# A change to a kernel

A Trainium2 kernel in raw Bass. Each change is traced through the code before it is run; then its result is given, and at the end why.

## The inputs

From the reference program:

~~~python
D_MODEL = 1024
BATCH = 1
SEQ = 1024
DEPTH = 1
GRID_W = 64
CTX_LEN = 256
D_MIX = D_MODEL
HG_WIDTH = D_MIX // 2
HG_HEAD_DIM = 128
HG_HEADS = HG_WIDTH // HG_HEAD_DIM
HG_EXPAND = 128
HG_KDIM = HG_HEADS * HG_EXPAND
POOL_WIDTH = D_MIX - HG_WIDTH
POOL_WINDOWS = (2, 4, 8, 16)
POOL_GROUP = POOL_WIDTH // len(POOL_WINDOWS)
IN_COLS = 2 * HG_KDIM + HG_KDIM + 2 * HG_WIDTH + POOL_WIDTH
CHUNK = 64
N_EXPERTS = 32
TOP_K = 4
D_FF = D_MODEL
SWIGLU_LIMIT = 7.0
SWIGLU_ALPHA = 1.702
MOE_BLOCK = 128
EPS = 1e-6
kernel_name = "hybrid_hgrn2_pool_moe_dit_block"
_drawn_inputs = setup_inputs
def setup_inputs(seed: int = 0) -> dict:
    key = jax.random.key(seed)
    ks = jax.random.split(key, 26)
    L, D, E, F = DEPTH, D_MODEL, N_EXPERTS, D_FF
    nrm = lambda k, s, sc: jax.random.normal(k, s, jnp.float32) * sc
    return {
        "x": nrm(ks[0], (BATCH, SEQ, D), 1.0),
        "c": nrm(ks[1], (BATCH, D), 1.0),
        "ctx": nrm(ks[2], (BATCH, CTX_LEN, D), 1.0),
        "c_ctx": nrm(ks[3], (D,), 1.0),
        "w_ada": nrm(ks[4], (L, D, 6 * D), 0.5 / math.sqrt(D)),
        "b_ada": nrm(ks[5], (L, 6 * D), 0.02),
        "g_pre_mix": 1.0 + nrm(ks[6], (L, D), 0.02),
        "g_post_mix": 1.0 + nrm(ks[7], (L, D), 0.02),
        "g_pre_ffn": 1.0 + nrm(ks[8], (L, D), 0.02),
        "g_post_ffn": 1.0 + nrm(ks[9], (L, D), 0.02),
        "w_in": nrm(ks[10], (L, D, IN_COLS), 1.0 / math.sqrt(D)),
        "w_out": nrm(ks[11], (L, D_MIX, D), 1.0 / math.sqrt(D_MIX)),
        "hgrn_lb_logits": nrm(ks[12], (L + 1, 2, HG_KDIM), 0.1),
        "hgrn_norm": 1.0 + nrm(ks[13], (L, HG_WIDTH), 0.02),
        "pool_w": nrm(ks[14], (L, len(POOL_WINDOWS), POOL_GROUP, POOL_GROUP), 1.0 / math.sqrt(POOL_GROUP)),
        "pool_scale": 1.0 + nrm(ks[15], (L, POOL_WIDTH), 0.1),
        "w_router": nrm(ks[16], (L, D, E), 1.0 / math.sqrt(D)),
        "b_router": nrm(ks[17], (L, E), 0.01),
        "w_gate": nrm(ks[18], (L, E, D, F), 1.0 / math.sqrt(D)),
        "b_gate": nrm(ks[19], (L, E, F), 0.01),
        "w_up": nrm(ks[20], (L, E, D, F), 1.0 / math.sqrt(D)),
        "b_up": nrm(ks[21], (L, E, F), 0.01),
        "w_down": nrm(ks[22], (L, E, F, D), 1.0 / math.sqrt(F)),
        "b_down": nrm(ks[23], (L, E, D), 0.01),
    }
def setup_inputs(seed=0):
    import zlib
    import numpy as np
    out = dict(_drawn_inputs(seed))
    spreads = {}
    factors = {'ctx': 6.955,
     'c_ctx': 8.0,
     'g_pre_mix': 3.838,
     'g_post_mix': 3.349,
     'g_post_ffn': 8.0,
     'hgrn_lb_logits': 8.0,
     'hgrn_norm': 5.713,
     'b_router': 3.001,
     'b_gate': 8.0,
     'b_up': 8.0,
     'b_down': 8.0}
    for name, (base, spread) in spreads.items():
        noise = np.random.default_rng([zlib.crc32(name.encode()), seed]).standard_normal(out[name].shape)
        drawn = base * np.exp(spread * noise) if base else spread * noise
        out[name] = __import__('jax').numpy.asarray(drawn.astype(out[name].dtype))
    for name, factor in factors.items():
        out[name] = (out[name] * factor).astype(out[name].dtype)
    return out
~~~

## The kernel

This version passes the check below. Parts that the changes do not touch are left out, as marked.

~~~python
import itertools
from contextlib import ExitStack
import concourse.bass as bass
from concourse import mybir
ALU = mybir.AluOpType
ACT = mybir.ActivationFunctionType
AX_X = mybir.AxisListType.X
F32 = mybir.dt.float32
BF16 = mybir.dt.bfloat16
U32 = mybir.dt.uint32
I32 = mybir.dt.int32
P = 128
# ... lines 13 to 16 left out
TOP_K = 4
# ... lines 18 to 25 left out
def hybrid_block_kernel(nc, x, c, ctx_tok, c_ctx, w_ada, b_ada, g_pre_mix, g_post_mix, g_pre_ffn,
                        g_post_ffn, w_in, w_out, lb_logits, hgrn_norm, pool_w, pool_scale, w_router,
                        b_router, w_gate, b_gate, w_up, b_up, w_down, b_down, out):
    SEQ, D = x.shape[1], x.shape[2]
    CTX = ctx_tok.shape[1]
    KT = D // P
    TL, TC = SEQ // P, CTX // P
    NT, TOK = TL + TC, SEQ + CTX
# ... lines 34 to 39 left out
    ITEMS = NE + TOP_K * SEQ // BLOCK - 1
# ... lines 41 to 44 left out
    with ExitStack() as st:
        def sem(name):
            return st.enter_context(nc.semaphore(name))
        def region(lo, hi):
            at = [16512 + int(lo * KIB)]
            def take(name, *shape, dt=F32, parts=P):
# ... lines 51 to 55 left out
                assert at[0] <= 16512 + hi * KIB, name
# ... lines 57 to 61 left out
        slot_dram = nc.dram_tensor("slot_rows", [P * ITEMS, 2], F32).ap()
        slot_rows = slot_dram.rearrange("(p i) c -> p (i c)", p=P)
# ... lines 64 to 127 left out
        w_route, top_v, top_f = r("w_route", TL, TOP_K), r("top_v", TL, 8), r("top_f", TL, 8)
# ... lines 129 to 152 left out
        slot_at_f, slot_at = r("slot_at_f", TL, TOP_K), r("slot_at", TL, TOP_K, dt=U32)
        slot_row = r("slot_row", TL, TOP_K, 2)
# ... lines 155 to 256 left out
        window.append(len(units))
        mixed(HEADS - 1)
        window.append(len(units))
        ada_before = [0]
        for u in units:
            ada_before.append(ada_before[-1] + (u[0] == "a"))
        def after_unit(*u):
            return [w[:len(u)] for w in units].index(u) + 1
        SLOTS = LEVELS + 6
        COST = {"f": 7.0, "q": 7.0, "u": 7.0, "v": 3.5, "a": 1.5, "p": 1.8, "t": 1.2}
        def shared(lo, hi, n):
            total = sum(COST[units[u][0]] for u in range(lo, hi))
            out, at, done = [], lo, 0.0
            for s in range(n):
                start = at
                while at < hi and (s == n - 1 or done < total * (s + 1) / n - 0.5):
                    done += COST[units[at][0]]
                    at += 1
                out.append(range(start, at))
            return out
        first_units, head_units = [], []
        for h in range(HEADS):
            lo, hi, mid = window[h], window[h + 1], by_levels[h]
            lo += 3
            first_units.append(range(lo - 3, lo))
            total = sum(COST[units[u][0]] for u in range(lo, hi))
            while sum(COST[units[u][0]] for u in range(lo, mid)) < total * LEVELS / SLOTS:
                mid += 1
            head_units.append(shared(lo, mid, LEVELS) + shared(mid, hi, SLOTS - LEVELS))
        SCAN = [[TL, TL + 1, *range(TL - 1)], [TL + 1, TL, *range(TL - 1, 0, -1)]]
        BATCHES = [(d, lo, min(lo + 4, TL + 1)) for d in range(2) for lo in range(0, TL + 1, 4)]
        BOXES = ((0, 1), (2, 3), (), ())
        def state_slot(n):
            return TL if n == 0 else n - 1
        XPARTS = ((0, 4, 0), (4, 4, 0), (TL, TC, 1))
        XGROUPS = [(k, t0, nt, s) for t0, nt, s in XPARTS for k in range(KT)]
        X_ACT = [*range(KT), *range(2 * KT, 3 * KT, 2)]
        X_DVE = [*range(KT, 2 * KT), *range(2 * KT + 1, 3 * KT, 2)]
        X_UNITS = (range(0, 2), range(2, 5), range(5, n_ada_first))
        ROOT_YX = len(XPARTS) + HEADS
        YX_BANK = (3, 1)
        FIN = ((0, 1), (1, 3), (3, 5), (5, 8))
        FIN_POOL = (2, 4, 6)
        vec_in, x_in, misc_in = sem("vec_in"), [sem(f"x_in{k}") for k in range(3)], sem("misc_in")
        ring_in = [sem(f"ring_in{s}") for s in range(len(ring))]
        consts, passed = sem("consts"), sem("passed")
        pool_chain, dve_chain, act_chain = sem("pool_chain"), sem("dve_chain"), sem("act_chain")
        vec_psum, vec_sb, cond_sig, cond_ready, lb_ready = (
            sem(n) for n in ("vec_psum", "vec_sb", "cond_sig", "cond_ready", "lb_ready"))
        lb_diff = sem("lb_diff")
        ada_psum, mod_ready = sem("ada_psum"), sem("mod_ready")
        sq_done, var_ready, root_ready = sem("sq_done"), sem("var_ready"), sem("root_ready")
        xn_ready = sem("xn_ready")
        xt0_psum, xt0_act, xt0_dve = sem("xt0_psum"), sem("xt0_act"), sem("xt0_dve")
        hx_act, hx_dve = sem("hx_act"), sem("hx_dve")
        proj_psum, proj_evac = sem("proj_psum"), sem("proj_evac")
        qk_ready, mix_keys, lev_psum, lev_put = (sem(n) for n in ("qk_ready", "mix_keys", "lev_psum", "lev_put"))
        diag_psum, diag_put = sem("diag_psum"), sem("diag_put")
        kT_psum, kT_ready, u_psum, state_ready = sem("kT_psum"), sem("kT_ready"), sem("u_psum"), sem("state_ready")
        o_psum, o_ready = sem("o_psum"), sem("o_ready")
        box_used = sem("box_used")
        gated = sem("gated")
        wo_in, x1_in, brow_in = sem("wo_in"), sem("x1_in"), sem("brow_in")
        diag_ready, zeros_set = sem("diag_ready"), sem("zeros_set")
        yx_psum, yx_used, xn2_ready, xt2_psum, xt2_ready = (
            sem(n) for n in ("yx_psum", "yx_used", "xn2_ready", "xt2_psum", "xt2_ready"))
        xn2_out, y_in = [sem(f"xn2_out{k}") for k in range(2)], [sem(f"y_in{t}") for t in range(TL)]
        logit_psum, pieces = sem("logit_psum"), sem("pieces")
        weighed, sum_inverse = sem("weighed"), sem("sum_inverse")
        top_diff, top_exp, mask_ready, cum_ready, pos_psum = (
            sem(n) for n in ("top_diff", "top_exp", "mask_ready", "cum_ready", "pos_psum"))
        diag_tab, tab_psum, tables, logit_read = (sem(n) for n in ("diag_tab", "tab_psum", "tables", "logit_read"))
        gu_in, dn_in = [[sem(f"{m}_in{k}") for k in range(KT)] for m in ("gu", "dn")]
        sel_ready, sel_psum, sel_read, gidx_ready, idx_ready, ids_ready = (
            sem(n) for n in ("sel_ready", "sel_psum", "sel_read", "gidx_ready", "idx_ready", "ids_ready"))
        xg_in, xT_psum, xT_ready = sem("xg_in"), sem("xT_psum"), sem("xT_ready")
        oh_ready, gu_used, gate_ready, gu_evac, sig_ready, h_ready = (
            sem(n) for n in ("oh_ready", "gu_used", "gate_ready", "gu_evac", "sig_ready", "h_ready"))
        hT_psum, hT_ready, d_used, yr_ready = sem("hT_psum"), sem("hT_ready"), sem("d_used"), sem("yr_ready")
        w_full_ready, wT_psum, wT_ready, y0_psum, y0_ready = (
# ... lines 337 to 344 stand in the diff
        W_GATE, W_UP, W_DOWN = (w[0].rearrange("e (k p) n -> e p k n", p=P) for w in (w_gate, w_up, w_down))
        Y0_LATE = range(TL - 3, TL)
        def y0_buffer(n):
            late = 2 * Y0_LATE[0]
            return (n % 4, n // 4) if n < late else (4 + (n - late) % 3, (n - late) // 3)
        def rows_begun(eng, bs):
            for b in bs:
                eng.wait_ge(y0_out[b], 16 * sum(y0_buffer(n)[0] == b for n in range(2 * TL)))
        def last_item(eng):
            return eng.value_load(int_n[0:1, 0:1], min_val=NE - 1, max_val=ITEMS - 1)
        def item_before_last(eng):
            return eng.value_load(int_n[0:1, 1:2], min_val=NE - 2, max_val=ITEMS - 2)
        def item_expert(eng, m):
            if isinstance(m, int) and m == 0:
                return 0
            return eng.value_load(int_e[0:1, bass.ds(m, 1)], min_val=0, max_val=NE - 1)
        def item_variant(eng, m):
            return eng.value_load(int_v[0:1, bass.ds(m, 1)], min_val=0, max_val=3)
        def item_second(eng, m):
            return eng.value_load(int_s[0:1, bass.ds(m, 1)], min_val=0, max_val=1)
        def last_item_of(eng, e):
            return eng.value_load(int_last[0:1, bass.ds(e, 1)], min_val=0, max_val=ITEMS - 1)
        def rows_of(w, e, k):
            return w[bass.ds(e, 1), :, k, :].rearrange("o p n -> p (o n)")
        def apart(eng):
            eng.sem_inc(passed, 1)
        def cols(w):
            return w[0].rearrange("(k p) n -> p k n", p=P)
        def chunk_is_used(eng, n):
            eng.wait_ge(proj_psum, chunks[n][1])
        block = st.enter_context(nc.Block())
        @block.sync
        def _(sp):
            def ring_load(n):
                at = 0
                for w, col, width in chunks[n][0]:
                    sp.dma_start(ring[homes[n]][:, :, at:at + width],
                                 cols(w)[:, :, col:col + width]).then_inc(ring_in[homes[n]], 16)
                    at += width
            for k, (t0, nt, _) in enumerate(XPARTS):
                src = x[0] if t0 < TL else ctx_tok[0]
                lo = t0 % TL * P
                sp.dma_start(x_all[:, t0:t0 + nt, :], src[lo:lo + nt * P, :].rearrange("(t p) d -> p t d", p=P)
                             ).then_inc(x_in[k], 16)
            for n in range(KT):
                ring_load(n)
            for n in range(KT, KT + 2):
                ring_load(n)
            sp.dma_start(wr_sb[:], w_router[0].rearrange("(k p) e -> p k e", p=P)).then_inc(misc_in, 16)
            sp.dma_start(br_sb[:], b_router).then_inc(misc_in, 16)
            sp.wait_ge(consts, 3)
            sp.dma_start(pw_sb[:], pool_w[0].rearrange("g c d -> c g d")).then_inc(misc_in, 16)
            for n in range(KT + 2, len(chunks)):
                chunk_is_used(sp, chunk_before(n))
                ring_load(n)
            sp.wait_ge(proj_psum, last_hx)
            for k in range(KT):
                sp.dma_start(wo_sb[:, k, :], w_out[0, k * P:(k + 1) * P, :]).then_inc(wo_in, 16)
            sp.wait_ge(qk_ready, 16 * (HEADS - 1) + 2)
            sp.wait_ge(diag_psum, 2 * HEADS)
            sp.wait_ge(box_used, NG)
            sp.dma_start(x1[:], x[0].rearrange("(t p) d -> p t d", p=P)).then_inc(x1_in, 16)
            sp.wait_ge(o_psum, 2 * HEADS)
            for part in range(3):
                for m, b in enumerate((b_gate, b_up)):
                    sp.dma_start(bias_rows[part * NE:(part + 1) * NE, m, :], b[0]).then_inc(brow_in, 16)
            sp.wait_ge(gated, 2 * HEADS)
            for k in range(KT):
                sp.dma_start(wgt[2][:, k, :], W_DOWN[0, :, k, :]).then_inc(dn_in[k], 16)
            for t in range(TL):
                sp.wait_ge(xn2_ready, t + 1)
                sp.dma_start(xn_dram[t * P:(t + 1) * P, :], xn_t[t % 2][:]).then_inc(xn2_out[t % 2], 16)
            sp.wait_ge(yx_psum, TL)
            for h in range(2):
                sp.dma_start(b_dn[h][:], b_down[0][:, h * HALF:(h + 1) * HALF]).then_inc(b_dn_in, 16)
            for k in range(KT):
                sp.dma_start(wgt[0][:, k, :], W_GATE[0, :, k, :]).then_inc(gu_in[k], 16)
                sp.dma_start(wgt[1][:, k, :], W_UP[0, :, k, :]).then_inc(gu_in[k], 16)
            sp.wait_ge(tables, 1)
            n_last = last_item(sp)
# ... lines 425 to 441 left out
        def _(pool):
# ... lines 443 to 504 left out
            for q in (3, 2, 1):
                link(G.affine_select(out=row_q[:], in_=row_q[:], compare_op=ALU.is_ge, fill=float(q - 1), base=-32 * q,
                                     pattern=[[0, 1]], channel_multiplier=1))
            for v in (1, 2):
                link(G.tensor_scalar(row_add[:, v, 0:1], row_q[:], 2.0, None, ALU.is_ge))
            for v in (0, 2):
                link(G.tensor_copy(row_add[:, v, 1:2], row_q[:]))
                link(G.iota(row_add[:, v, 2:3], pattern=[[0, 1]], base=4 * (SEQ + P) + 3, channel_multiplier=4,
                            allow_small_or_imprecise_dtypes=True))
                link(G.tensor_tensor(row_add[:, v, 2:3], row_add[:, v, 2:3], row_q[:], ALU.subtract))
            pool.sem_inc(consts, 1)
            pool.wait_ge(zeros_set, 1)
            pool.wait_ge(mod_ready, 1)
            for b in range(Y_ZERO):
                pool.dma_start(y_dram[SEQ + b * P:SEQ + (b + 1) * P, :], box[0][:, 0:D]).then_inc(y_added, 16)
            pool.dma_start(slot_rows, box[0][:, 0:2 * ITEMS]).then_inc(slots_begun, 16)
            pool.wait_ge(lev_put, 2 * HEADS * LEVELS)
            link(G.memset(slot_ids[:], 0.5))
            for v, which, width, base in ((0, 1, QUARTER_BLOCK, 0), (1, 0, HALF_BLOCK, 0), (2, 0, HALF_BLOCK, 0),
                                          (2, 1, QUARTER_BLOCK, HALF_BLOCK), (3, 0, BLOCK, 0)):
                link(G.iota(iota_b[:], pattern=[[0, BLOCK // width], [1, width]], base=base, channel_multiplier=0,
                            allow_small_or_imprecise_dtypes=True))
                link(G.tensor_copy(slot_ids[:, v, which * BLOCK:(which + 1) * BLOCK], iota_b[:]))
            pool.sem_inc(ids_ready, 1)
            R3 = slice(0, 3 * NE)
            pool.wait_ge(brow_in, 16 * 6)
            link(G.memset(bias_pc[:], 0.0))
            link(G.tensor_copy(bias_pc[R3], bias_rows[R3]))
            link(G.tensor_tensor(bias_rows[R3], bias_rows[R3], bias_pc[R3], ALU.subtract))
            link(G.tensor_copy(bias_pc[NE:2 * NE], bias_rows[NE:2 * NE]))
            link(G.tensor_copy(bias_pc[2 * NE:3 * NE], bias_rows[2 * NE:3 * NE]))
            link(G.tensor_tensor(bias_rows[2 * NE:3 * NE], bias_rows[2 * NE:3 * NE], bias_pc[2 * NE:3 * NE],
                                 ALU.subtract))
            G.tensor_copy(bias_pc[2 * NE:3 * NE], bias_rows[2 * NE:3 * NE]).then_inc(pieces, 1)
            def weigh(t):
                pool.wait_ge(sum_inverse, t - TL + 3)
                link(G.tensor_scalar(w_route[:, t, :], w_route[:, t, :], w_sum[:, t:t + 1], None, ALU.mult))
                link(G.tensor_scalar(w_full[:, t, :], iota_e[:], top_f[:, t, 0:1], w_route[:, t, 0:1], ALU.is_equal,
                                     ALU.mult))
                for j in range(1, TOP_K):
                    link(G.tensor_scalar(oh_j[:, t, :], iota_e[:], top_f[:, t, j:j + 1], w_route[:, t, j:j + 1],
                                         ALU.is_equal, ALU.mult))
                    last = G.tensor_tensor(w_full[:, t, :], w_full[:, t, :], oh_j[:, t, :], ALU.add)
                    if j < TOP_K - 1:
                        link(last)
                last.then_inc(w_full_ready, 1)
                pool.wait_ge(w_full_ready, t + 1)
                rest = w_full
                for piece in range(3):
                    part = rtab_bf[:, t, 3 + piece * NE:3 + (piece + 1) * NE]
                    link(G.tensor_copy(part, rest[:, t, :]))
                    if piece < 2:
                        link(G.tensor_tensor(rtab[:, t, :], rest[:, t, :], part, ALU.subtract))
                        rest = rtab
            for t in range(TL - 2, TL):
                weigh(t)
            pool.sem_inc(weighed, 1)
            for k in range(2):
                pool.wait_ge(xn2_out[k], 16 * TL // 2)
            pool.wait_ge(tables, 1)
            n_last = last_item(pool)
            def gather(m):
                pool.wait_ge(gidx_ready, m + 1)
                if not (isinstance(m, int) and m < 1):
                    pool.wait_ge(xT_psum, m * 2)
                apart(pool)
                G.indirect_dma_start(xg[:], None, xn_dram,
                                     bass.IndirectOffsetOnAxis(ap=gidx[:, 0:1], axis=0)).then_inc(xg_in, 16)
            def scatter(m):
                pool.wait_ge(y_added, m * 48 + 16 * Y_ZERO)
                pool.wait_ge(yr_ready, m + 1)
                pool.wait_ge(idx_ready, m + 1)
                apart(pool)
                G.tensor_copy(sidx_cur[:], sidx_tab[:, bass.ds(m, 1), :].rearrange("p o h -> p (o h)")
                              ).then_inc(sidx_copied, 1)
                pool.wait_ge(sidx_copied, m + 1)
                apart(pool)
                G.indirect_dma_start(y_halves, bass.IndirectOffsetOnAxis(ap=sidx_cur[:, 0:1], axis=0),
                                     yrow[:, 0:HALF], None, compute_op=ALU.add).then_inc(y_added, 16)
                for q in range(2):
# ... lines 585 to 595 stand in the diff
                link(G.tensor_scalar(out_[:], out_[:], float(a), None, ALU.is_equal))
# ... lines 597 to 607 stand in the diff
                               ).then_inc(slots_in, 16)
            for f, lo in ((2, HALF_BLOCK), (3, 0)):
                for j in range(4):
                    pool.dma_start(by_form[f][j * QUARTER_BLOCK:(j + 1) * QUARTER_BLOCK],
                                   slot_rows[lo:lo + QUARTER_BLOCK]).then_inc(slots_in, 16)
            pool.wait_ge(slots_in, 16 * 11)
            def where(v, w):
                return v[:].unsqueeze(2).to_broadcast([P, ITEMS, 2])
            link(G.tensor_tensor(by_form[0][:], by_form[0][:], where(in_whole, 2), ALU.mult))
            link(G.tensor_tensor(by_form[2][:], by_form[2][:], where(in_both, 2), ALU.mult))
            link(G.tensor_tensor(by_form[3][:], by_form[3][:], where(in_quarter, 2), ALU.mult))
            link(G.tensor_tensor(by_form[2][:], by_form[2][:], by_form[3][:], ALU.add))
            link(G.tensor_tensor(by_form[2][:], by_form[2][:], by_form[0][:], ALU.add))
            link(G.tensor_tensor(in_half[:], in_half[:], in_both[:], ALU.add))
            link(G.tensor_tensor(in_both[:], in_both[:], in_quarter[:], ALU.add))
            link(G.tensor_tensor(by_form[1][:], by_form[1][:], where(in_half, 2), ALU.mult))
            link(G.tensor_tensor(by_form[1][:], by_form[1][:], by_form[0][:], ALU.add))
            link(G.memset(gidx_tab[:], 0.0))
            for s, ps_ in enumerate((slice(0, HALF_BLOCK), slice(HALF_BLOCK, P))):
                link(G.tensor_scalar(set_rows[0][ps_], by_form[1 + s][ps_, :, 0], -1.0, 0.0, ALU.add, ALU.max))
            link(G.tensor_copy(gidx_tab[:, 0:ITEMS], set_rows[0][:]))
            pool.wait_ge(idx_ready, 4)
            late = slice(4, ITEMS)
            for s in range(2):
                rows_s, form = set_rows[s], by_form[1 + s]
                link(G.tensor_copy(w_tab[:, late, s], form[:, late, 1]))
                link(G.tensor_scalar(rows_s[:], form[:, :, 0], 0.0, spare[:, s:s + 1], ALU.is_equal, ALU.mult))
                link(G.tensor_tensor(form[:, :, 1], form[:, :, 0], rows_s[:], ALU.add))
                link(G.tensor_scalar(rows_s[:], form[:, :, 0], 0.0, -1.0, ALU.is_gt, ALU.mult))
                link(G.tensor_tensor(rows_s[:], form[:, :, 1], rows_s[:], ALU.add))
            a, b = by_form[0][:, :, 0], by_form[0][:, :, 1]
            link(G.tensor_scalar(a, in_half[:], row_add[:, 1, 0:1], None, ALU.mult))
            link(G.tensor_scalar(b, set_rows[0][:], 2.0, None, ALU.mult))
            link(G.tensor_tensor(a, a, b, ALU.add))
            link(G.tensor_copy(sidx_tab[:, late, 0], by_form[0][:, late, 0]))
            link(G.tensor_scalar(row_q[:], row_q[:], -2.0, None, ALU.add))
            link(G.tensor_scalar(a, in_both[:], row_q[:], 2.0, ALU.mult, ALU.add))
            link(G.tensor_scalar(b, set_rows[1][:], 4.0, None, ALU.mult))
            link(G.tensor_tensor(a, a, b, ALU.add))
            link(G.tensor_copy(sidx_tab[:, late, 1], by_form[0][:, late, 0]))
            link(G.tensor_scalar(b, b, 3.0, None, ALU.add))
            link(G.tensor_scalar(a, b, -1.0, row_add[:, 0, 2:3], ALU.mult, ALU.add))
            link(G.tensor_tensor(a, a, in_both[:], ALU.mult))
            link(G.tensor_tensor(a, a, b, ALU.add))
            link(G.tensor_copy(sidx_tab[:, late, 2], by_form[0][:, late, 0]))
            pool.sem_inc(idx_ready, ITEMS)
            def next_gather(m):
                pool.wait_ge(xT_psum, m * 2)
                apart(pool)
                G.tensor_copy(gidx[:], gidx_tab[:, bass.ds(m, 1)]).then_inc(gidx_copied, 1)
                pool.wait_ge(gidx_copied, m - 3)
                apart(pool)
                G.indirect_dma_start(xg[:], None, xn_dram,
                                     bass.IndirectOffsetOnAxis(ap=gidx[:, 0:1], axis=0)).then_inc(xg_in, 16)
            rows_begun(pool, range(len(y0_sb)))
            n_before = item_before_last(pool)
            with pool.Fori(0, n_before) as i:
                scatter(i)
                next_gather(i + 4)
            scatter(n_before)
            scatter(n_last)
            pool.wait_ge(xg_in, n_last * 16 + 48)
            for t in FIN_POOL:
                pool.wait_ge(fin_scaled, t + 1)
                G.tensor_tensor(x1[:, t, :], x1[:, t, :], y_all[:, t, :], ALU.add).then_inc(fin_pool, 1)
        @block.scalar
        def _(act):
            A = nc.scalar
            count = [0]
            def link(ins):
                count[0] += 1
                ins.then_inc(act_chain, 1)
                act.wait_ge(act_chain, count[0])
            def root(n, lo, hi):
                act.wait_ge(var_ready, n + 1)
                A.activation(rs_s[:, lo:hi], rs_v[:, lo:hi], ACT.Sqrt).then_inc(root_ready, 1)
            for row, n, src in ((V_BADA, 48, b_ada), (V_GPM, KT, g_pre_mix), (V_GQM, KT, g_post_mix),
                                (V_GPF, KT, g_pre_ffn), (V_GQF, KT, g_post_ffn), (V_C, KT, c),
                                (V_CC, KT, c_ctx), (V_NORM, HEADS, hgrn_norm), (V_SCALE, NG, pool_scale)):
                flat = src if len(src.shape) == 1 else src[0]
# ... lines 688 to 695 left out
            def evacuate(us):
                for ui in us:
# ... lines 698 to 714 left out
                    elif kind == "f":
# ... lines 716 to 718 left out
                        lo, hi = ((0, 512), (512, SEQ), (SEQ, TOK))[part]
                        A.activation(sig_f[d][:, lo:hi], b[:, 0:hi - lo], ACT.Sigmoid)
                        A.activation(sig_k[d][:, lo:hi], b[:, 0:hi - lo], ACT.Sigmoid, scale=-1.0
# ... lines 722 to 787 left out
            for h in range(HEADS):
# ... lines 789 to 796 left out
                for j, (d, lo, hi) in enumerate(BATCHES):
# ... lines 798 to 800 left out
                    A.copy(kT_sb[j % 2][:, 0:(hi - lo) * P], ps[:, 5, 0:(hi - lo) * P]).then_inc(kT_ready, 1)
# ... lines 802 to 880 left out
            def weighted_rows(m):
# ... lines 882 to 885 left out
                for s in range(2):
                    last = A.activation(yrow[:, s * HALF:(s + 1) * HALF], ps[:, 4 + s, :], ACT.Copy,
                                        scale=w_tab[:, bass.ds(m, 1), s:s + 1].rearrange("p o s -> p (o s)"))
# ... lines 889 to 909 left out
            for g, (lo, hi) in enumerate(FIN):
                for t in range(lo, hi):
# ... lines 912 to 914 left out
                root(ROOT_YX + 2 * TL + g, lo, hi)
        @block.vector
        def _(dve):
# ... lines 918 to 924 left out
            def rsqrt(n, lo, hi, width):
                n = n_root[0]
                n_root[0] += 1
                c_ = slice(lo, hi)
# ... lines 929 to 1000 left out
            def box_means(g):
                w = WINDOWS[g]
                dve.wait_ge(y_added, 16 * Y_ZERO)
                dve.wait_ge(slots_begun, 16)
# ... lines 1005 to 1045 left out
            for h in range(HEADS):
# ... lines 1047 to 1088 left out
                for j, (d, lo, hi) in enumerate(BATCHES):
                    dve.wait_ge(u_psum, 6 * h + j + 1)
                    for n in range(lo, hi):
# ... lines 1092 to 1100 left out
                        if n < hi - 1:
# ... lines 1102 to 1119 left out
            def choose(t):
# ... lines 1121 to 1127 left out
                for j in range(1, TOP_K):
# ... lines 1129 to 1137 left out
                V.tensor_scalar(w_route[:, t, :], top_v[:, t, 0:TOP_K], top_v[:, t, 0:1], None, ALU.subtract
                                ).then_inc(top_diff, 1)
            def weigh(t):
# ... lines 1141 to 1145 left out
                for j in range(1, TOP_K):
# ... lines 1147 to 1149 left out
                    if j < TOP_K - 1:
# ... lines 1151 to 1192 left out
            link(V.tensor_reduce(out=by_e[:, 1, :], in_=many[:], axis=AX_X, op=ALU.add))
# ... lines 1194 to 1204 left out
            link(V.tensor_reduce(out=tab_it[:, 0:1], in_=is_it[:], axis=AX_X, op=ALU.add))
# ... lines 1206 to 1209 left out
            link(V.tensor_reduce(out=of_it[:], in_=of_e[:], axis=AX_X, op=ALU.add))
# ... lines 1211 to 1233 left out
            def build_sel(m, lk):
                e = item_expert(dve, m)
                v = item_variant(dve, m)
                lk(V.tensor_scalar(posb[:], pos[:, :, bass.ds(e, 1)].rearrange("p t o -> p (t o)"),
                                   tab_b[:, bass.ds(m, 1)], None, ALU.subtract))
                V.tensor_tensor(sel[:], slot_ids[:, bass.ds(v, 1), :].to_broadcast([P, TL, 2 * BLOCK]),
                                posb[:].unsqueeze(2).to_broadcast([P, TL, 2 * BLOCK]), ALU.is_equal
                                ).then_inc(sel_ready, 1)
            def slots(m, lk, first=False):
# ... lines 1243 to 1249 left out
                def of_set(s, lo, hi):
                    return t3[:, bass.ds(second, 1) if s else slice(0, 1), lo:hi]
                V.tensor_reduce(out=tok_f[:, 0:1], in_=of_set(0, 0, 2).rearrange("p o r -> p (o r)"), axis=AX_X,
                                op=ALU.add)
                lk(V.tensor_reduce(out=tok_f[:, 1:2], in_=of_set(1, 0, 2).rearrange("p o r -> p (o r)"), axis=AX_X,
# ... lines 1255 to 1257 left out
                for s in range(2):
                    V.tensor_reduce(out=w_tab[:, bass.ds(m, 1), s:s + 1].rearrange("p o s -> p (o s)"),
                                    in_=of_set(s, 3, RW).rearrange("p o (a e) -> p e (o a)", a=3)[
                                        :, bass.ds(e, 1), :].rearrange("p o a -> p (o a)"), axis=AX_X, op=ALU.add)
# ... lines 1262 to 1269 left out
                for s, lo, hi in ((0, 0, 1), (1, 1, 3)):
                    last = V.scalar_tensor_tensor(out=sidx_tab[:, bass.ds(m, 1), lo:hi].rearrange("p o h -> p (o h)"),
                                                  in0=row_mul[:, bass.ds(v, 1), lo:hi].rearrange("p o h -> p (o h)"),
                                                  scalar=row_f[:, s:s + 1],
                                                  in1=row_add[:, bass.ds(v, 1), lo:hi].rearrange("p o h -> p (o h)"),
                                                  op0=ALU.mult, op1=ALU.add)
                last.then_inc(idx_ready, 1)
            def one_hot(out, m):
                return V.tensor_scalar(out[:], part_e[:].to_broadcast([P, P]), tab_e[:, bass.ds(m, 1)], None,
# ... lines 1279 to 1295 left out
            def find_slots():
# ... lines 1297 to 1311 left out
                for j in range(0, TOP_K, 2):
# ... lines 1313 to 1316 left out
                    link(V.tensor_reduce(out=slot_at_f[:, :, j:j + 2], in_=of_j[:], axis=AX_X, op=ALU.add))
                link(V.tensor_copy(slot_at[:], slot_at_f[:]))
                link(V.tensor_scalar(slot_at_f[:], slot_const[:, :, 0:1].to_broadcast([P, TL, TOP_K]), 1.0, None,
                                     ALU.add))
                V.tensor_tensor(slot_row[:, :, :, 0:1].rearrange("p t j o -> p t (j o)"), slot_at_f[:],
                                slot_const[:, :, 1:2].to_broadcast([P, TL, TOP_K]), ALU.add)
                dve.wait_ge(weighed, 1)
                V.tensor_copy(slot_row[:, :, :, 1:2].rearrange("p t j o -> p t (j o)"), w_route[:]
                              ).then_inc(slots_found, 1)
# ... lines 1326 to 1358 left out
            for g, (lo, hi) in enumerate(FIN):
                dve.wait_ge(fin_sq, hi)
                c_ = slice(lo, hi)
# ... lines 1362 to 1368 left out
                for t in range(lo, hi):
# ... lines 1370 to 1376 left out
        def _(pe):
# ... lines 1378 to 1393 left out
            def run(us):
                for ui in us:
# ... lines 1396 to 1429 left out
                    else:
                        for k in range(KT):
# ... lines 1432 to 1436 left out
                            elif kind == "f":
                                h, d, part = a[:3]
                                lo, hi = ((0, 512), (512, SEQ), (SEQ, TOK))[part]
                                last = T.matmul(b[:, 0:hi - lo], w[:, k, d * P:(d + 1) * P], hxT[:, k, lo:hi], **go)
# ... lines 1441 to 1468 left out
            def queries_of_level(at, w):
                return bass.AP(Q2, at, [[2 * SEQ, P], [2 * w, P // (2 * w)], [SEQ + w, 2], [1, w]])
            for h in range(HEADS):
# ... lines 1472 to 1494 left out
                for j, (d, lo, hi) in enumerate(BATCHES):
# ... lines 1496 to 1499 left out
                    for n in range(lo, hi):
# ... lines 1501 to 1510 left out
                    for n in range(lo, hi):
# ... lines 1512 to 1710 left out
            def small_down(m, parts):
                for k0, (_, N, bank) in itertools.product((0, KT // 2), parts):
                    C = N * D // P
                    for k in range(k0, k0 + KT // 2):
                        if bank == parts[0][2]:
                            pe.wait_ge(dn_in[k], m * 16 + 16)
                        at, kk = divmod(k, KT * N // P)
# ... lines 1718 to 1778 left out
~~~

## The check

Each version is built for the chip and then run in the instruction-level simulator with its race detector on. The run must end, and the outputs must be finite and agree with the reference within bounds. A version can fail by a data race, a semaphore race, a deadlock, NaN or inf, wrong values, a read of memory that it has not written, or a refusal by the build. The simulator fills memory that was never written with NaN and refuses most reads of bytes that still belong to an earlier tile. The race detector takes semaphore waits and drains, with what follows from them, as order. Queue order serves between TensorE's matmuls and transposes, except in the row-tile case below; on another engine it does not order a compute instruction's write after an earlier compute instruction's read, whatever the distance. It also counts as data races, when nothing orders them, two engines on one PSUM bank and 32-partition quadrant, reads included; two matmuls from different row tiles of one tiling mode into one bank and quadrant; and two Pool instructions in which different Q7 cores both read or both write the same 16 partitions, the cores being counted from each operand's start partition. A wait on an engine's compute instruction covers its earlier compute instructions. Most reads of SBUF or PSUM bytes last written under another tensor's name are refused, padding included.

## Change 1, to the kernel above

~~~diff
--- before.py
+++ after.py
@@ -337,8 +337,9 @@
             sem(n) for n in ("w_full_ready", "wT_psum", "wT_ready", "y0_psum", "y0_ready"))
         b_dn_in, y0_out = sem("b_dn_in"), [sem(f"y0_out{b}") for b in range(len(y0_sb))]
         sidx_copied, y_added = sem("sidx_copied"), sem("y_added")
-        slots_begun, slots_found, slots_put, slots_in, gidx_copied = (
-            sem(n) for n in ("slots_begun", "slots_found", "slots_put", "slots_in", "gidx_copied"))
+        slots_begun, slots_found, slots_in, gidx_copied = (
+            sem(n) for n in ("slots_begun", "slots_found", "slots_in", "gidx_copied"))
+        slots_put = [sem(f"slots_put{n}") for n in range(2)]
         fin_sq, fin_scaled, fin_dve, fin_pool, out_done = (
             sem(n) for n in ("fin_sq", "fin_scaled", "fin_dve", "fin_pool", "out_done"))
         Y_ZERO = 2
@@ -585,11 +586,13 @@
                     G.indirect_dma_start(y_quarters, bass.IndirectOffsetOnAxis(ap=sidx_cur[:, 1 + q:2 + q], axis=0),
                                          yrow[:, HALF + q * QUARTER:HALF + (q + 1) * QUARTER], None,
                                          compute_op=ALU.add).then_inc(y_added, 16)
-            def put_slots(ts):
-                for t in ts:
-                    for j in range(TOP_K):
-                        G.indirect_dma_start(slot_dram, bass.IndirectOffsetOnAxis(ap=slot_at[:, t, j:j + 1], axis=0),
-                                             slot_row[:, t, j, :], None).then_inc(slots_put, 16)
+            def put_slots(lo, hi):
+                for n in range(lo, hi):
+                    t, j = divmod(n, TOP_K)
+                    if n >= 2:
+                        pool.wait_ge(slots_put[n % 2], 16 * (n // 2))
+                    G.indirect_dma_start(slot_dram, bass.IndirectOffsetOnAxis(ap=slot_at[:, t, j:j + 1], axis=0),
+                                         slot_row[:, t, j, :], None).then_inc(slots_put[n % 2], 16)
             gather(0)
             for out_, a in ((in_whole, 3), (in_half, 1), (in_both, 2), (in_quarter, 0)):
                 link(G.tensor_copy(out_[:], int_v[:, 0:ITEMS]))
@@ -597,11 +600,14 @@
             gather(1)
             pool.wait_ge(slots_begun, 16)
             pool.wait_ge(slots_found, 1)
+            put_slots(0, 6)
             gather(2)
-            put_slots(range(TL))
+            put_slots(6, 24)
             gather(3)
+            put_slots(24, TL * TOP_K)
             pool.wait_ge(sel_psum, 4)
-            pool.wait_ge(slots_put, 16 * TL * TOP_K)
+            for p in slots_put:
+                pool.wait_ge(p, 16 * TL * TOP_K // 2)
             pool.dma_start(by_form[0][:], slot_rows).then_inc(slots_in, 16)
             for j in range(2):
                 pool.dma_start(by_form[1][j * HALF_BLOCK:(j + 1) * HALF_BLOCK], slot_rows[0:HALF_BLOCK]
~~~

### Trace

1. The diff, hunk by hunk.
- Hunk 1: the single semaphore `slots_put` becomes a list, `slots_put = [sem(f"slots_put{n}") for n in range(2)]`. The other four names keep their semaphores.
- Hunk 2: `put_slots(ts)` becomes `put_slots(lo, hi)`. It works over flat numbers n with `t, j = divmod(n, TOP_K)`, adds a wait from n = 2 on, and increments `slots_put[n % 2]`. It touches `slot_dram`, `slot_at`, `slot_row`.
- Hunk 3: the 32 puts, formerly all between `gather(2)` and `gather(3)`, are split as 0..5 before `gather(2)`, 6..23 between the gathers and 24..31 after `gather(3)`. The final wait becomes one wait per semaphore.

2. Hunk 1, the names. The tuple unpacking has four names on the left and four strings on the right. `slots_put0` and `slots_put1` are distinct names, and `sem` is the function defined at the top. The total grows by one semaphore. Counting the printed declarations gives about 140 with a short ring list. The Trainium skill's overview page gives 256 per NeuronCore. The lists `ring` and `y0_sb`, whose lengths size two of the semaphore lists, are left out, so the exact total cannot be formed, but one more is small growth. The printed uses of the old `slots_put` are the put and the final wait, and both are rewritten.

3. Hunk 2, index coverage. SEQ = 1024, so TL = 8, TOP_K = 4 and TL * TOP_K = 32.
- n = 0: t = 0, j = 0. n = 5: t = 1, j = 1. n = 23: t = 5, j = 3. n = 24: t = 6, j = 0. n = 31: t = 7, j = 3.
- The ranges 0..5, 6..23 and 24..31 cover each pair (t, j) once.

The operands `slot_at[:, t, j:j + 1]` and `slot_row[:, t, j, :]` are those of the removed body, with shapes [128, 1] and [128, 2]. No put is lost or doubled.

4. Hunk 2, the semaphore values by hand. Could a wait ask for an increment not yet issued?
- n = 0, 1: no wait; they increment semaphores 0 and 1.
- n = 2: waits semaphore 0 at 16, which put 0 alone supplies. n = 3: semaphore 1 at 16, from put 1.
- n = 6, the first of the second call: semaphore 0 at 48, from puts 0, 2, 4, all issued in the first call.
- n = 24: semaphore 0 at 192, from the twelve even puts 0..22.
- n = 31: semaphore 1 at 240, from the fifteen odd puts 1..29.

Each threshold equals the sum of the increments issued earlier on that semaphore. A wait therefore needs only DMAs already started, and those depend on nothing later in the Pool stream.

5. Can a threshold be met by the wrong increments? The DMA page of the Trainium skill warns that two DMAs in flight on one semaphore can meet a wait early, since a later DMA's engine completions fill the count. Put n here is issued only after every earlier put of its parity has reached its full count. Hence at most one DMA is in flight per semaphore, and the two that may be in flight together, n - 1 and n, count on different ones. The warning's condition does not arise.

6. Final waits. Each gives 16 * 8 * 4 // 2 = 256. Each semaphore receives 16 puts of 16, which is 256. Both are waited before `pool.dma_start(by_form[0][:], slot_rows)`, so the loads of `slot_rows` follow all 32 scatters. The later `by_form[1..3]` loads sit behind the same waits on the same queue.

7. Hunk 3, the first call. Six puts now run before `gather(2)`. Are their sources ready? `pool.wait_ge(slots_found, 1)` precedes them. In `find_slots` the increment sits on the last `V.tensor_copy` into `slot_row[..., 1:2]`; the `slot_at` copy is linked and the `slot_row[..., 0:1]` write is earlier on the same engine. By the check's rule, a wait on an engine's compute instruction covers its earlier compute instructions. `pool.wait_ge(slots_begun, 16)` also precedes the calls, so the zero fill of `slot_dram` has landed before any scatter touches it. Nothing is read unwritten and no write overlaps the fill.

8. Deadlock through the new order. `gather(2)` waits `gidx_ready` at 3 and `xT_psum` at 4; `gather(3)` waits 4 and 6. The puts ahead of `gather(2)` delay it by three rounds of DMAs, but their waits finish by themselves. The wait on `slots_found`, which needs the vector engine, already stood ahead of `gather(2)`. `weighed`, which `find_slots` waits for, is incremented by Pool before `gather(0)`. For puts 24..31 the move past `gather(3)` puts them behind `xT_psum` at 6. That progress concerns items 0..2, while in the printed lines the slot table's consumers begin only with the `by_form` loads. No cycle closes.

9. Reuse of the sources. Puts 24..31 read `slot_at` and `slot_row` later than before. Could a writer of those bytes run meanwhile? Before the change too, Pool itself waited for the completion of the puts at its wait on `slots_put`. A writer ordered after the puts through that wait is still ordered after them, since the new waits stand at the same place. The take order of the region is partly left out, so aliases cannot be listed.

10. `apart(pool)`. `gather`, `scatter` and `next_gather` put `apart(pool)` between their waits and the indirect DMA, while the new puts follow a wait directly. Does that matter? The thresholds in `scatter` and `next_gather` depend on a loop variable, and `gather` is written for either kind of m. The new thresholds are Python integers. The helper only increments `passed`, and no printed wait reads `passed`, so it orders nothing here. The Trainium skill does not say that a fixed wait directly before a Pool DMA is illegal; some doubt about the builder remains.

11. Overlapping scatters. Two puts, n - 1 and n, may write `slot_dram` together. The removed code let up to 32 do so, and the added waits only reduce the overlap. Each token and choice has its own slot, and nothing in the diff alters `slot_at`. The index values and their uniqueness per DMA stay as they were. The loop variable `p` in the final wait shadows no printed name on the Pool block.

12. Weighing. Counts, coverage, order of source writes and order of the final loads all hold. The riskiest new access is the early group of puts 0..5 into `slot_dram` before `gather(2)`; it is closed by `pool.wait_ge(slots_begun, 16)` and `pool.wait_ge(slots_found, 1)`. The residual risk is the direct wait before an indirect DMA. The forecast is that the version passes.

Verdict before the run: it passes the check (chance of passing: 89 in 100).

### Result

The version passed the check.

## Why change 1 passed

A near version failed with a semaphore race:

~~~text
SemaphoreRace: Pool (I-874) waits for semaphore $238 slots_put >= 16, which can be met by Pool (I-868) (incremented it to 16) and also by Pool (I-871) (incremented it to 32): on hardware the wait may pass after either.
~~~

From that version to this one:

~~~diff
--- before.py
+++ after.py
@@ -338,6 +338,7 @@
         b_dn_in, y0_out = sem("b_dn_in"), [sem(f"y0_out{b}") for b in range(len(y0_sb))]
         sidx_copied, y_added = sem("sidx_copied"), sem("y_added")
-        slots_begun, slots_found, slots_put, slots_in, gidx_copied = (
-            sem(n) for n in ("slots_begun", "slots_found", "slots_put", "slots_in", "gidx_copied"))
+        slots_begun, slots_found, slots_in, gidx_copied = (
+            sem(n) for n in ("slots_begun", "slots_found", "slots_in", "gidx_copied"))
+        slots_put = [sem(f"slots_put{n}") for n in range(2)]
         fin_sq, fin_scaled, fin_dve, fin_pool, out_done = (
             sem(n) for n in ("fin_sq", "fin_scaled", "fin_dve", "fin_pool", "out_done"))
@@ -590,7 +591,7 @@
                     t, j = divmod(n, TOP_K)
                     if n >= 2:
-                        pool.wait_ge(slots_put, 16 * (n - 1))
+                        pool.wait_ge(slots_put[n % 2], 16 * (n // 2))
                     G.indirect_dma_start(slot_dram, bass.IndirectOffsetOnAxis(ap=slot_at[:, t, j:j + 1], axis=0),
-                                         slot_row[:, t, j, :], None).then_inc(slots_put, 16)
+                                         slot_row[:, t, j, :], None).then_inc(slots_put[n % 2], 16)
             gather(0)
             for out_, a in ((in_whole, 3), (in_half, 1), (in_both, 2), (in_quarter, 0)):
@@ -606,5 +607,6 @@
             put_slots(24, TL * TOP_K)
             pool.wait_ge(sel_psum, 4)
-            pool.wait_ge(slots_put, 16 * TL * TOP_K)
+            for p in slots_put:
+                pool.wait_ge(p, 16 * TL * TOP_K // 2)
             pool.dma_start(by_form[0][:], slot_rows).then_inc(slots_in, 16)
             for j in range(2):
~~~

The riskiest place is the throttle that keeps two scatters in flight: from n = 2 on, a put waits for the put two before it while the put just before it may still be running. With `pool.wait_ge(slots_put[n % 2], 16 * (n // 2))` each semaphore counts one parity. At n = 2, `slots_put0` can reach 16 only by put 0; at n = 31, `slots_put1` reaches 240 only by the fifteen odd puts 1 to 29. No later put of that parity is issued until the earlier one is complete, so each wait has one possible meaning.

The near version used `pool.wait_ge(slots_put, 16 * (n - 1))` on one semaphore. At n = 2 it asked for 16 with puts 0 and 1 both in flight. The message says the wait of I-874 for 16 can be met by I-868 or by I-871; those are likely puts 0 and 1. The rule is in the message, and the Trainium skill's DMA page gives the same hazard: DMAs in flight on one semaphore can satisfy a wait early.

The final loop asks each semaphore for 256, the sum of its sixteen puts, before `by_form` is loaded. The puts stand behind the waits on `slots_found` and `slots_begun`, which cover their sources and the zero fill.

The trace in hindsight. The forecast was right. Step 5 decided it: at most one put in flight per semaphore, so no other increment can meet the wait. The near version's message confirms that this was the real risk. Steps 4 and 6 recount correctly: 48 at n = 6, 192 at n = 24, 240 at n = 31, 256 at the end. Step 8 overcounts the delay: ahead of `gather(2)` Pool waits only for puts 0 to 3, which is two rounds and not three, since puts 4 and 5 are issued and not waited for there. Step 2 could not total the semaphores because the lists `ring` and `y0_sb`, whose lengths size two of the semaphore lists, are left out; the build accepted the extra one. Step 10's doubt about a wait directly before an indirect DMA is settled for the build and simulator; no chip run is shown. Step 11's claim that each token and choice has its own slot rests on left-out lines of `find_slots`.

To carry over. When DMAs are throttled to two in flight, check that every increment of a wait's semaphore that the wait does not count is ordered after the wait or after the increments that it counts; alternating two semaphores by parity achieves this, while one shared count with the near version's wait for 16 * (n - 1), which leaves out a put still in flight, does not.
